# Hybrid block: retention and latent-attention heads, output projection, gated norm, MLP

A Trainium2 kernel in raw Bass, and a series of changes to it. Each change is traced through the code, then its result is given.

The kernel runs one block in which retention heads and latent-attention heads work side by side, followed by an output projection, an MLP and a final norm. The sync engine streams weight chunks into four `raw` buffers; ACT rounds each chunk into `hi`, DVE puts the remainder into `lo`, and the PE multiplies both against split activations. Per head, the PE forms retention scores in `ps_x` and turned values in `ps_y`, DVE applies decay and removes the mean of the values, and ACT and DVE then normalise the result by its variance and gate it; GpSimd takes part of the elementwise products. Several SBUF buffers share addresses, such as `sq_lo` on `sq` and `sq_hi` on `rv`. Counted semaphores order every hand-over between the engines, most waits asking for a count derived from the head or chunk index.

## The inputs

The reference program's inputs, by name, type and shape:

~~~text
x: float32 [1, 256, 2048]
meta_tokens: float32 [16, 2048]
norm_mix_g: float32 [1, 2048]
w_in: float32 [1, 2048, 4928]
ret_out_g: float32 [1, 1024]
q_norm_g: float32 [1, 512]
w_uq: float32 [1, 512, 1536]
kv_norm_g: float32 [1, 256]
w_uk: float32 [1, 256, 1024]
w_uv: float32 [1, 256, 1024]
mla_out_g: float32 [1, 1024]
w_o: float32 [1, 2048, 2048]
norm_mlp_g: float32 [1, 2048]
w_up: float32 [1, 2048, 8192]
w_down: float32 [1, 8192, 2048]
final_norm_g: float32 [2048]
~~~

## The kernel

This version passes the check below. Parts that the changes do not touch are left out, as marked.

~~~python
from contextlib import ExitStack
import numpy as np
import concourse.bass as bass
from concourse import mybir
F32 = mybir.dt.float32
F32R = mybir.dt.float32r
ALU = mybir.AluOpType
ACT = mybir.ActivationFunctionType
AX = mybir.AxisListType
P = 128
D = 2048
FRAMES = 256
META = 16
TOK = META + FRAMES
CHUNK = 64
HEADS = 8
HD = 128
NOPE, ROPE = 128, 64
QL, KVL = 512, 256
DFF = 8192
EPS = 1e-6
KT = D // P
W = KT * P
RAWS = 4
PLAN = [("kv", 0), ("kv", 1), *(("cq", k) for k in range(QL // P)), ("kr", 0), ("V", 0)]
# ... lines 26 to 28 left out
CHUNK_OF = {name: c for c, name in enumerate(PLAN)}
BLOCK_OF = {name: b for b, name in enumerate(n for n in PLAN if n[0] not in "VM")}
HALF_OF = {name: w for w, name in enumerate(n for n in PLAN if n[0] in ("cq", "q", "gate"))}
LAST = ("gate", HEADS - 1)
C_GATE7 = CHUNK_OF[LAST]
C_WO, B_WO, W_WO = len(PLAN), len(BLOCK_OF), len(HALF_OF)
C_MLP, B_MLP, W_MLP = C_WO + KT, B_WO + KT, W_WO + KT
HALF_F = DFF // P // 2
TILES = FRAMES // P
GROUP = 512
GROUPS = D // GROUP
PER_CHUNK = W // GROUP
DOWN = HALF_F // PER_CHUNK
C_HALF = HALF_F + GROUPS * DOWN
B_HALF = HALF_F
C_END = C_MLP + 2 * C_HALF
WO_ORDER = [*range(HEADS - 1), *range(HEADS, 2 * HEADS), HEADS - 1]
POOL_TILE = 4
PIECES = ((0, 0, 2), (0, 2, 4), (1, 0, 4), (0, 4, 8), (1, 4, 8))
X_PARTS = ((0, 2), (2, 4), (4, 8), (8, 12), (12, 16))
ACT_SCALED = 1024
M_R, M_K = 2 * QL, 3 * QL
K_ID, K_CEN, K_ONE, K_DIST, K_MASK, K_LG, K_COSR, K_SINR, K_COSM, K_SINM, K_EPS, K_SEL = (
    0, 128, 256, 384, 896, 1312, 1320, 1592, 1864, 2136, 2432, 2433)
K_END = 2435
G_MIX, G_Q, G_KV, G_RET, G_MLA, G_MLP, G_FIN = 0, 16, 20, 22, 30, 38, 54
G_END = 70
TOKEN_TILES = ((0, P), (P, P), (2 * P, META))
Q0K, Q1K = META + P, TOK
SCORES = Q0K + Q1K
D_B, D_C, D_END = FRAMES, FRAMES + 192, 512
EVENTS = """hi_ready lo_ready chunk_used acc_read half_b
x_hi x_lo meta_pad ssx ss_x_ps ss_k_ps rx_sd rstdx cq_raw cq_sq cq_sum cq_hi cq_lo kv_var
kv_raw kv_sq kv_sum kv_sd kv_scaled kv_hi kv_lo kr_raw kr_z kr_hi kr_lo tables stat
col_ps fq_x fq_v fq_sd fq v_ps v_ready qr_ps kn_ps qn_hi qn_lo qr_sw qr_u qr_z qr_hi qr_lo kn_hi kn_lo
mla_s_ps mla_s mla_max mla_exp mla_inv mla_p pt_ps pt_m pt_f mla_o_ps mla_o mla_sq mla_ss mla_ss_ps mla_sd
mla_rstd mla_a mla_a_pool mla_hi mla_lo
rq_raw rq_sw rq_cos rq_sin rq_ready rk_raw rk_cos rk_sin rk_ready decay ret_s_ps ret_y_ps ret_s ret_v
ret_o_ps ret_o cen_ps cen ret_mu ones_r ret_sq ret_sq_hi ret_sq_lo var_ps ret_sd ret_inv ret_y ret_a ret_hi ret_lo
gate_raw gate_z gate_exp gate_den gate_inv gate
x_back wo_res ht_ps ht gfin m_hi m_lo h_sq h_ss h_ss_ps h_sd h_rstd
up_z up_r up_sq up_hi up_lo dn_ps dn_h fin_ss fin_g fin_pre fin_sd fin_rstd fin_act fin_dve stored
gains_landed consts_landed table_in
w_0a w_0b w_0c w_1a w_1c part_hi part_lo""".split()
def hymba_block(nc, w_in, w_o, w_up, w_down, x_all, x_frames, gains_in, consts_in, gfin_in, out):
    ctx = ExitStack()
    with ctx:
        sem = {n: ctx.enter_context(nc.semaphore(n)) for n in EVENTS}
        raw_landed = [ctx.enter_context(nc.semaphore(f"raw_landed{i}")) for i in range(RAWS)]
        x_part = [ctx.enter_context(nc.semaphore(f"x_part{i}")) for i in range(len(X_PARTS))]
        at = (nc.sbuf_base + 31) // 32 * 32
        arena = ctx.enter_context(nc.sbuf_tensor("arena", [P, (nc.sbuf_usable_end - at) // 4 - 16], F32))
        here = [at]
        def place(name, shape, dt=F32):
            t = nc.alloc_sbuf_tensor_at(name, [P] + shape, dt, offset=here[0])
            size = 4
            for n in shape:
                size *= n
            here[0] += (size + 31) // 32 * 32
            return t
        raw = [place(f"raw{i}", [W]) for i in range(RAWS)]
        hi = [place(f"hi{i}", [W], F32R) for i in range(2)]
        lo = [place(f"lo{i}", [W], F32R) for i in range(2)]
        xs = place("xs", [KT, 2 * TOK], F32R)
        hid_at = here[0]
        hid = place("hid", [HALF_F, 2 * TOK], F32R)
        rest_at = hid_at + HALF_F * 2 * FRAMES * 4
        here[0] = rest_at
        krs = place("krs", [2, 2, TOK], F32R)
        assert hid_at + HALF_F * 2 * TOK * 4 <= here[0]
        rv_at = here[0]
        rv = place("rv", [TOK])
        ret_s = place("ret_s", [D_END])
        fstat_at = here[0]
        rq = place("rq", [FRAMES])
        cen = place("cen", [FRAMES])
        gate = place("gate", [FRAMES])
        stats = place("stats", [6])
        fq_x = place("fq_x", [2])
        fq = place("fq", [2])
        res_at = here[0]
        res = place("res", [TILES, D])
        half_at = here[0]
        half_b = [place(f"half_b{i}", [FRAMES]) for i in range(2)]
        gains = place("gains", [G_END])
        consts = place("consts", [K_END])
        rstdx = place("rstdx", [TOK])
        sum_sq = place("sum_sq", [FRAMES])
        rstd = place("rstd", [FRAMES])
        sq_at = here[0]
        sq = place("sq", [FRAMES])
        z = place("z", [FRAMES])
        r = place("r", [FRAMES])
        t2 = place("t2", [FRAMES])
        ones_r = place("ones_r", [P], F32R)
        mu = place("mu", [3])
        assert here[0] <= nc.sbuf_usable_end
        here[0] = hid_at + 2 * KT * TOK * 4
        mla_o = place("mla_o", [HEADS, FRAMES])
        cq = place("cq", [QL // P, FRAMES])
        cqs = place("cqs", [QL // P, 2 * FRAMES], F32R)
        ckv = place("ckv", [KVL // P, TOK])
        ckvs = place("ckvs", [KVL // P, 2 * TOK], F32R)
        pt_f = place("pt_f", [3 * P])
        probs = place("probs", [SCORES])
# ... lines 134 to 169 left out
        kr_z = place("kr_z", [2, TOK])
        assert here[0] <= res_at + TILES * D * 4
        here[0] = half_at
        fin_sq = place("fin_sq", [GROUP])
        here[0] = fstat_at
        fin_ss = place("fin_ss", [TILES, GROUPS])
        fin_pre = place("fin_pre", [TILES])
        fin_sd = place("fin_sd", [TILES])
        fin_rstd = place("fin_rstd", [TILES])
        here[0] = rv_at
        sq_hi = place("sq_hi", [FRAMES], F32R)
        here[0] = sq_at
        sq_lo = place("sq_lo", [FRAMES], F32R)
        def bank(name):
            return ctx.enter_context(nc.psum_tensor(name, [P, 512], F32))
        acc = [bank(f"acc{i}") for i in range(2)]
        ps_qn, ps_qr, ps_kn, ps_v, ps_x, ps_y = (bank(n) for n in ("ps_qn", "ps_qr", "ps_kn", "ps_v", "ps_x", "ps_y"))
        turned = (ps_qn, ps_qr)
        down_acc = ((ps_kn, ps_v), (ps_qn, ps_qr))
        gfin = consts[:, K_DIST:K_DIST + D]
        ident = consts[:, K_ID:K_ID + P]
        center = consts[:, K_CEN:K_CEN + P]
# ... lines 192 to 200 left out
        def gain(col):
            return gains[:, bass.ds(col, 1)]
        def halves(t, c, part):
            return t[c % 2][:, part * W // 2:(part + 1) * W // 2]
        def raw_half(c, part):
            return raw[c % RAWS][:, part * W // 2:(part + 1) * W // 2]
        block = ctx.enter_context(nc.Block())
        @block.sync
        def _(sp):
            def load(src, c, more=0):
                if c >= RAWS:
                    sp.wait_ge(sem["lo_ready"], 2 * (c - RAWS) + 2 + 2 * more)
                sp.dma_start(raw[c % RAWS][:], src).then_inc(raw_landed[c % RAWS], 16)
            def piece(c, a, b, landed):
                sp.dma_start(raw[c][:, a * P:b * P], w_in[c, :, a * P:b * P]).then_inc(landed, 16)
            def x_load(n):
                a, b = X_PARTS[n]
                sp.dma_start(x_in[:, a:b, :], x_all[:, a:b, :]).then_inc(x_part[n], 16)
# ... lines 219 to 239 left out
            sp.wait_ge(sem["mla_o_ps"], HEADS)
            sp.wait_ge(sem["ret_o_ps"], HEADS)
            sp.dma_start(h_res[:], x_frames).then_inc(sem["x_back"], 16)
            with sp.Fori(1, KT // 4) as i:
# ... lines 244 to 265 left out
        def _(pe):
            def mm(o, l, m, start=True, stop=True):
                return pe.matmul(o, l, m, start=start, stop=stop)
# ... lines 269 to 288 left out
            def x_wide(k):
                return xs[:, k, :].rearrange("p (a t) -> p a t", a=2)[:, :, META:]
            def x_hi(k):
                return xs[:, k, META:TOK]
            def inside(steps):
                return lambda k: steps[k]() if k in steps else None
# ... lines 295 to 313 left out
            def first_pair():
                for n, (c, k0, k1) in enumerate(PIECES):
                    pe.wait_ge(sem["part_lo"], n + 1)
                    for k in range(k0, k1):
                        if c == 0:
                            pe.wait_ge(sem["x_lo"], k + 1)
                        m = narrow_step(c, k, c)
                    if c == 0 and k1 == 8:
                        m.then_inc(sem["chunk_used"], 1)
                for c in range(2):
                    pe.wait_ge(sem["lo_ready"], 2 * c + 2)
                    for k in range(8, KT):
                        if c == 0:
                            pe.wait_ge(sem["x_lo"], k + 1)
                        m = narrow_step(c, k, c)
                        if c == 1 and k == 8:
                            m.then_inc(sem["chunk_used"], 1)
                    m.then_inc(sem["chunk_used"], 1)
            def frames(name, ready=None):
                wide(CHUNK_OF[name], BLOCK_OF[name], x_wide, x_hi, ready=ready)
# ... lines 334 to 399 left out
            def mla_turn(h):
# ... lines 401 to 404 left out
                pe.transpose(ps_v[0:META, 0:P], probs[:, P:P + META], ident)
                pe.transpose(ps_v[0:META, P:2 * P], probs[:, Q0K + 2 * P:], ident).then_inc(sem["pt_ps"], 1)
            def mla_values(h):
                pe.wait_ge(sem["pt_f"], h + 1)
# ... lines 409 to 413 left out
                mm(ps_qn[:, 3 * CHUNK:FRAMES], v_all[0:META, 2, col], pt_m[0:META, 3 * CHUNK:], False,
                   True).then_inc(sem["mla_o_ps"], 1)
            def ret_scores(g):
                p = min((g + 1) // 2, HEADS // 2 - 1)
                pe.wait_ge(sem["rq_ready"], g + 1)
                pe.wait_ge(sem["rk_ready"], g + 1)
                pe.wait_ge(sem["acc_read"], BLOCK_OF["v", g] + 1)
                pe.wait_ge(sem["qn_lo"], p + 1)
                if g:
                    pe.wait_ge(sem["ret_sd"], g)
                mm(ps_x[:, 0:D_B], rk[:, 0:P], rq[:])
                mm(ps_x[:, D_B:D_C], rk[:, P:2 * P], rq[:, CHUNK:])
                mm(ps_x[0:META, D_C:], rk[:, 2 * P:], rq[:, 3 * CHUNK:]).then_inc(sem["ret_s_ps"], 1)
                pe.transpose(ps_y[:, 0:P], rv[:, 0:P], ident)
                pe.transpose(ps_y[:, P:2 * P], rv[:, P:2 * P], ident)
                pe.transpose(ps_y[0:META, 2 * P:3 * P], rv[:, 2 * P:], ident).then_inc(sem["ret_y_ps"], 1)
            def ret_values(g):
                p = min((g + 1) // 2, HEADS // 2 - 1)
                pe.wait_ge(sem["ret_s"], 2 * g + 2)
                pe.wait_ge(sem["ret_v"], 2 * g + 2)
                pe.wait_ge(sem["qr_sw"], 2 * p + 2)
                pe.wait_ge(sem["qr_u"], 2 * p + 2)
                mm(ps_qr[:, 0:FRAMES], ret_v[:, 0:P], ret_s[:, 0:D_B], True, False)
                mm(ps_qr[:, CHUNK:FRAMES], ret_v[:, P:2 * P], ret_s[:, D_B:D_C], False, False)
                mm(ps_qr[:, 3 * CHUNK:FRAMES], ret_v[0:META, 2 * P:], ret_s[0:META, D_C:], False,
                   True).then_inc(sem["ret_o_ps"], 1)
            def ret_var(g):
                pe.wait_ge(sem["ones_r"], 1)
                pe.wait_ge(sem["ret_sq_hi"], g + 1)
                pe.wait_ge(sem["ret_sq_lo"], g + 1)
                mm(ps_y[:, 0:FRAMES], ones_r[:], sq_lo[:], True, False)
                mm(ps_y[:, 0:FRAMES], ones_r[:], sq_hi[:], False, True).then_inc(sem["var_ps"], 1)
            first_pair()
            frames(("cq", 0))
            frames(("cq", 1))
            pe.wait_ge(sem["consts_landed"], 16)
            pe.wait_ge(sem["ssx"], 8)
            mm(ps_x[:, 0:TOK], ones, x_sq[:, 0, :]).then_inc(sem["ss_x_ps"], 1)
            for n in range(TILES):
                mm(ps_y[:, n:n + 1], x_sq[:, 0, META + n * P:META + n * P + P], ones[:, 0:1])
            pe.wait_ge(sem["kv_sum"], 1)
            mm(ps_v[:, 0:TOK], ones, kv_sq[:, 0, :]).then_inc(sem["ss_k_ps"], 1)
            frames(("cq", 2))
            frames(("cq", 3))
# ... lines 458 to 479 left out
            def mla_total():
                pe.wait_ge(sem["mla_ss"], HEADS)
                mm(ps_kn[:, 0:FRAMES], ones, sum_sq[:]).then_inc(sem["mla_ss_ps"], 1)
            frames(LAST, ready=inside({
                3: lambda: ret_scores(HEADS - 1), 7: mla_total, 13: lambda: ret_values(HEADS - 1)}))
            def hid_wide(k):
                return hid[:, k, :].rearrange("p (a t) -> p a t", a=2)[:, :, META:]
            def hid_hi(k):
                return hid[:, k, META:TOK]
            def wo_block(j, **more):
                wide(C_WO + j, B_WO + j, lambda k: hid_wide(WO_ORDER[k]), lambda k: hid_hi(WO_ORDER[k]), **more)
            def mixed(k, j):
# ... lines 492 to 494 left out
                if tile < HEADS:
                    pe.wait_ge(sem["ret_lo"], tile + 1)
                else:
                    pe.wait_ge(sem["mla_lo"], tile - HEADS + 1)
# ... lines 499 to 515 left out
                def m_parts(k):
                    pe.wait_ge(sem["m_lo"], k + 1)
                def up(j, more=0, ready=None):
                    wide(c0 + j, b0 + j, x_wide, x_hi, more, more, ready=ready)
# ... lines 520 to 570 left out
        def _(act):
            def copy(o, i):
                return act.activation(o, i, ACT.Copy)
# ... lines 574 to 580 left out
            def b_copy(c, w, more=0):
                act.wait_ge(sem["chunk_used"], 2 * c + 2 + 2 * more)
                return copy(half_b[w % 2][:], acc_of[0][:, FRAMES:]).then_inc(sem["half_b"], 1)
# ... lines 584 to 593 left out
            act.wait_ge(sem["meta_pad"], 1)
            copy(cen[:], sum_sq[:]).then_inc(sem["table_in"], 1)
            def piece_hi(c, a, b, landed):
                act.wait_ge(landed, 16)
                return copy(hi[c][:, a * P:b * P], raw[c][:, a * P:b * P])
# ... lines 599 to 603 left out
            def x_square(n):
                act.activation(x_sq[:, 4 * n:4 * n + 4, :], x_in[:, 4 * n:4 * n + 4, :],
                               ACT.Square).then_inc(sem["ssx"], 1)
            piece_hi(0, 0, 2, sem["w_0a"]).then_inc(sem["part_hi"], 1)
            act.wait_ge(sem["gains_landed"], 16)
# ... lines 609 to 627 left out
            act.wait_ge(sem["acc_read"], 2)
            act.activation(kv_sq[:], ckv[:], ACT.Square).then_inc(sem["kv_sq"], 1)
            def wide_of(name):
                wide_block(CHUNK_OF[name], BLOCK_OF[name], HALF_OF[name])
            def cq_block(k):
                wide_of(("cq", k))
                act.wait_ge(sem["acc_read"], BLOCK_OF["cq", k] + 1)
                act.activation(cq_sq[:, k, :], cq[:, k, :], ACT.Square).then_inc(sem["cq_sq"], 1)
                act.activation(cqs[:, k, 0:FRAMES], cq[:, k, :], ACT.Identity,
                               scale=gain(G_Q + k)).then_inc(sem["cq_hi"], 1)
# ... lines 638 to 644 left out
            act.wait_ge(sem["kv_scaled"], 2)
            copy(ckvs[:, :, 0:TOK], ckv[:]).then_inc(sem["kv_hi"], 1)
            cq_block(3)
            def crossed(name, plain, swapped_):
                c, a = CHUNK_OF[name], acc[BLOCK_OF[name] % 2]
                split_hi(c + 2, 0)
                act.wait_ge(sem["chunk_used"], 2 * c + 2)
                copy(plain[:], a[:, 0:TOK])
                copy(swapped_[0:64, :], a[64:128, 0:TOK])
                copy(swapped_[64:128, :], a[0:64, 0:TOK]).then_inc(sem["acc_read"], 1)
                split_hi(c + 2, 1)
            crossed(("kr", 0), zk, swk)
            act.wait_ge(sem["kr_z"], 2)
            copy(krs[:, :, 0, :], kr_z[:]).then_inc(sem["kr_hi"], 1)
            copy(ones_r[:], ones).then_inc(sem["ones_r"], 1)
            act.wait_ge(sem["fq_v"], 1)
            act.activation(fq[:], fq_x[:], ACT.Sqrt, scale=float(NOPE + ROPE)).then_inc(sem["fq_sd"], 1)
            def v_read(n):
                tile, g = n % 3, n // 3
                t0, tn = TOKEN_TILES[tile]
                act.wait_ge(sem["v_ps"], n + 1)
                copy(v_all[0:tn, tile, g * GROUP:(g + 1) * GROUP], v_banks[n][0:tn, :]).then_inc(sem["v_ready"], 1)
            for n in range(3):
                v_read(n)
            split_hi(CHUNK_OF["V", 0] + 2, 0)
            split_hi(CHUNK_OF["V", 0] + 2, 1)
            def mla_round_in(p):
                c = CHUNK_OF["M", p]
                split_hi(c + 2, 0)
                if p == 0:
                    act.wait_ge(sem["kr_lo"], 1)
                copy(qn[:, 0, :], ps_x[:]).then_inc(sem["qn_hi"], 1)
                act.wait_ge(sem["qr_ps"], p + 1)
                copy(qr_s[0:64, :], ps_qr[64:128, 0:FRAMES]).then_inc(sem["qr_sw"], 1)
                copy(qr_s[64:128, :], ps_qr[0:64, 0:FRAMES]).then_inc(sem["qr_sw"], 1)
                act.wait_ge(sem["kn_ps"], p + 1)
                copy(kn[:, 0, 0, :], ps_kn[:, 0:TOK]).then_inc(sem["kn_hi"], 1)
                act.wait_ge(sem["chunk_used"], 2 * c + 2)
                copy(kn[:, 1, 0, :], ps_v[:, 0:TOK]).then_inc(sem["kn_hi"], 1)
                split_hi(c + 2, 1)
                act.wait_ge(sem["qr_z"], p + 1)
                copy(qr[:, 0, :], qr_u[:]).then_inc(sem["qr_hi"], 1)
            def q_block(h):
                wide_of(("q", h))
                act.wait_ge(sem["acc_read"], BLOCK_OF["q", h] + 1)
                copy(swq[0:64, :], zq[64:128, :]).then_inc(sem["rq_sw"], 1)
                copy(swq[64:128, :], zq[0:64, :]).then_inc(sem["rq_sw"], 1)
            def v_block(h):
                c = CHUNK_OF["v", h]
                split_hi(c + 2, 0)
                split_hi(c + 2, 1)
# ... lines 696 to 700 left out
            def mla_turned(h):
                act.wait_ge(sem["pt_ps"], h + 1)
                copy(pt_m[0:META, :], ps_v[0:META, 0:FRAMES]).then_inc(sem["pt_m"], 1)
            def mla_square(h):
                act.wait_ge(sem["mla_o"], h + 1)
                act.activation(t2[:], mla_o[:, h, :], ACT.Square).then_inc(sem["mla_sq"], 1)
            def ret_decay(g):
                if g:
                    act.wait_ge(sem["ret_s"], 2 * g)
                act.activation(decay[:], dist, ACT.Exp, scale=consts[:, K_LG + g:K_LG + g + 1]).then_inc(sem["decay"], 1)
            def ret_out(g):
                act.wait_ge(sem["ret_o_ps"], g + 1)
                copy(cen[:], ps_qr[:, 0:FRAMES]).then_inc(sem["cen"], 1)
                act.activation(sq[:], ps_qr[:, 0:FRAMES], ACT.Square).then_inc(sem["ret_sq"], 1)
                act.activation(sq_hi[:], ps_qr[:, 0:FRAMES], ACT.Square).then_inc(sem["ret_sq_hi"], 1)
            def ret_root(g):
                act.wait_ge(sem["var_ps"], g + 1)
                act.activation(z[:], ps_y[:, 0:FRAMES], ACT.Sqrt, bias=eps, scale=1.0 / HD).then_inc(sem["ret_sd"], 1)
            def ret_round(g):
                act.wait_ge(sem["ret_a"], g + 1)
                copy(hid[:, g, META:TOK], cen[:]).then_inc(sem["ret_hi"], 1)
            def gate_exp(g):
                act.wait_ge(sem["gate_z"], g + 1)
                act.activation(gate[:], gate_z[:], ACT.Exp, scale=-1.0).then_inc(sem["gate_exp"], 1)
# ... lines 725 to 747 left out
            act.wait_ge(sem["mla_ss_ps"], 1)
            act.activation(rstd[:], ps_kn[:, 0:FRAMES], ACT.Sqrt, bias=eps, scale=1.0 / (HEADS * HD)).then_inc(sem["mla_sd"], 1)
            def mla_round(k):
                if k < POOL_TILE:
# ... lines 752 to 769 left out
            def wo_block(j, j0, more=0):
                wide_block(C_WO + j0, B_WO + j0, W_WO + j0, more)
                act.wait_ge(sem["acc_read"], B_WO + j0 + 1 + more)
                act.activation(sq[:], h_res[:, j, :], ACT.Square).then_inc(sem["h_sq"], 1)
                act.activation(xs[:, j, META:TOK], h_res[:, j, :], ACT.Identity,
                               scale=gain(G_MLP + j)).then_inc(sem["m_hi"], 1)
            def turned_read(n):
                act.wait_ge(sem["ht_ps"], n + 1)
                for t in range(TILES):
                    copy(res[:, t, n * GROUP:(n + 1) * GROUP], turned[t][:]).then_inc(sem["ht"], 1)
            for j in range(KT):
                wo_block(j, j)
# ... lines 782 to 826 left out
        def _(dve):
            def tt(o, a, b, op):
                return dve.tensor_tensor(o, a, b, op)
            def split_lo(c, part, more=0):
                if c >= C_END:
                    return
                dve.wait_ge(sem["hi_ready"], 2 * c + part + 1 + 2 * more)
                tt(halves(lo, c, part), raw_half(c, part), halves(hi, c, part).bitcast(F32),
                   ALU.subtract).then_inc(sem["lo_ready"], 1)
            def sum_ab(o, b, w, wmore=0):
                dve.wait_ge(sem["half_b"], w + 1 + wmore)
                return tt(o, acc[b % 2][:, 0:FRAMES], half_b[w % 2][:], ALU.add)
# ... lines 839 to 843 left out
            def piece_lo(c, a, b, done, count):
                dve.wait_ge(sem[done], count)
                q = slice(a * P, b * P)
                return tt(lo[c][:, q], raw[c][:, q], hi[c][:, q].bitcast(F32), ALU.subtract)
            def x_rests(n):
                for k in range(*X_PARTS[n]):
                    x_rest(k)
            def x_sum(n, step):
                dve.wait_ge(sem["ssx"], step)
                tt(x_sq[:, 0:n, :], x_sq[:, 0:n, :], x_sq[:, n:2 * n, :], ALU.add).then_inc(sem["ssx"], 1)
            def kv_read(c):
                dve.wait_ge(sem["chunk_used"], 2 * c + 2)
                dve.tensor_copy(ckv[:, c, :], acc[c % 2][:, 0:TOK]).then_inc(sem["acc_read"], 1)
# ... lines 857 to 881 left out
            def cq_block(k):
# ... lines 883 to 889 left out
                else:
                    dve.wait_ge(sem["cq_sum"], k)
                    tt(cq_ss[:], cq_ss[:], cq_sq[:, k, :], ALU.add).then_inc(sem["cq_sum"], 1)
                dve.wait_ge(sem["cq_hi"], k + 1)
                dve.scalar_tensor_tensor(out=cqs[:, k, FRAMES:], in0=cq[:, k, :], scalar=gain(G_Q + k),
                                         in1=cqs[:, k, 0:FRAMES].bitcast(F32), op0=ALU.mult,
                                         op1=ALU.subtract).then_inc(sem["cq_lo"], 1)
            cq_block(0)
            cq_block(1)
# ... lines 899 to 914 left out
            dve.wait_ge(sem["kv_hi"], 1)
            tt(ckvs[:, :, TOK:], ckv[:], ckvs[:, :, 0:TOK].bitcast(F32), ALU.subtract).then_inc(sem["kv_lo"], 1)
            dve.wait_ge(sem["consts_landed"], 16)
            tt(cos_r, cos_r, rstdx[:], ALU.mult).then_inc(sem["tables"], 1)
# ... lines 919 to 922 left out
            dve.wait_ge(sem["acc_read"], BLOCK_OF["kr", 0] + 1)
            tt(kr_t[:], zk[:], cos_m, ALU.mult).then_inc(sem["kr_raw"], 1)
            tt(kr_s[:], swk[:], sin_m, ALU.mult).then_inc(sem["kr_raw"], 1)
            dve.wait_ge(sem["kr_raw"], 2)
            tt(kr_t[:], kr_t[:], kr_s[:], ALU.add).then_inc(sem["kr_raw"], 1)
            dve.wait_ge(sem["kr_raw"], 3)
            tt(kr_t[:], kr_t[:], rstdx[:], ALU.mult).then_inc(sem["kr_raw"], 1)
# ... lines 930 to 933 left out
            dve.wait_ge(sem["col_ps"], 1)
            dve.tensor_scalar(fq_x[:], ps_y[:, 0:2], EPS / D, EPS * EPS, ALU.mult, ALU.add).then_inc(sem["fq_x"], 1)
            dve.wait_ge(sem["fq_x"], 1)
            dve.scalar_tensor_tensor(out=fq_x[:], in0=ps_y[:, 2:4], scalar=1.0 / QL, in1=fq_x[:], op0=ALU.mult,
                                     op1=ALU.add).then_inc(sem["fq_v"], 1)
            split_lo(c + 2, 1)
            dve.wait_ge(sem["kr_hi"], 1)
            tt(krs[:, :, 1, :], kr_z[:], krs[:, :, 0, :].bitcast(F32), ALU.subtract).then_inc(sem["kr_lo"], 1)
            dve.wait_ge(sem["fq_sd"], 1)
            dve.reciprocal(fq[:], fq[:]).then_inc(sem["fq"], 1)
            def v_read(n):
                tile, g = n % 3, n // 3
                t0, tn = TOKEN_TILES[tile]
                if n < 5:
                    dve.wait_ge(sem["v_ps"], n + 1)
                else:
                    dve.wait_ge(sem["chunk_used"], 2 * CHUNK_OF["V", 0] + 2)
                dve.tensor_copy(v_all[0:tn, tile, g * GROUP:(g + 1) * GROUP],
                                v_banks[n][0:tn, :]).then_inc(sem["v_ready"], 1)
            for n in range(3, 6):
                v_read(n)
            split_lo(CHUNK_OF["V", 0] + 2, 0)
            split_lo(CHUNK_OF["V", 0] + 2, 1)
            def mla_rest_in(p):
                c = CHUNK_OF["M", p]
                split_lo(c + 2, 0)
                dve.wait_ge(sem["qn_hi"], p + 1)
                tt(qn[:, 1, :], ps_x[:], qn[:, 0, :].bitcast(F32), ALU.subtract).then_inc(sem["qn_lo"], 1)
                dve.wait_ge(sem["qr_sw"], 2 * p + 2)
                tt(qr_u[:], ps_qr[:, 0:FRAMES], cos_m[:, META:], ALU.mult).then_inc(sem["qr_u"], 1)
                tt(qr_s[:], qr_s[:], sin_m[:, META:], ALU.mult).then_inc(sem["qr_u"], 1)
                dve.wait_ge(sem["qr_u"], 2 * p + 2)
                tt(qr_u[:], qr_u[:], qr_s[:], ALU.add).then_inc(sem["qr_z"], 1)
                for j in range(2):
                    dve.wait_ge(sem["kn_hi"], 2 * p + j + 1)
                    tt(kn[:, j, 1, :], (ps_kn, ps_v)[j][:, 0:TOK], kn[:, j, 0, :].bitcast(F32),
                       ALU.subtract).then_inc(sem["kn_lo"], 1)
                split_lo(c + 2, 1)
                dve.wait_ge(sem["qr_hi"], p + 1)
                tt(qr[:, 1, :], qr_u[:], qr[:, 0, :].bitcast(F32), ALU.subtract).then_inc(sem["qr_lo"], 1)
            def q_sum(h):
                c = CHUNK_OF["q", h]
# ... lines 976 to 978 left out
            def q_rope(h):
                dve.wait_ge(sem["rq_sw"], 2 * h + 2)
                tt(swq[:], swq[:], sin_r[:, META:], ALU.mult).then_inc(sem["rq_sin"], 1)
                dve.wait_ge(sem["rq_sin"], h + 1)
                dve.wait_ge(sem["rq_cos"], h + 1)
                tt(rq[:], rq[:], swq[:], ALU.add).then_inc(sem["rq_ready"], 1)
            def k_rope(h):
                c = CHUNK_OF["k", h]
                split_lo(c + 2, 0)
                dve.wait_ge(sem["acc_read"], BLOCK_OF["k", h] + 1)
                tt(swk[:], swk[:], sin_r, ALU.mult).then_inc(sem["rk_sin"], 1)
                split_lo(c + 2, 1)
                dve.wait_ge(sem["rk_sin"], h + 1)
                dve.wait_ge(sem["rk_cos"], h + 1)
                tt(rk[:], rk[:], swk[:], ALU.add).then_inc(sem["rk_ready"], 1)
            def v_norm(h):
                c, b = CHUNK_OF["v", h], BLOCK_OF["v", h]
                split_lo(c + 2, 0)
                dve.wait_ge(sem["chunk_used"], 2 * c + 2)
                tt(rv[:], acc[b % 2][:, 0:TOK], rstdx[:], ALU.mult).then_inc(sem["acc_read"], 1)
                split_lo(c + 2, 1)
            def mla_softmax(h):
                dve.wait_ge(sem["mla_s_ps"], h + 1)
                if h == 0:
                    dve.wait_ge(sem["fq"], 1)
                for n, (c0, keys) in enumerate(((0, Q0K), (Q0K, Q1K))):
                    dve.scalar_tensor_tensor(out=probs[:, c0:c0 + keys], in0=ps_qn[:, c0:c0 + keys], scalar=fq[:, n:n + 1],
                                             in1=mask[:, c0:c0 + keys], op0=ALU.mult, op1=ALU.add).then_inc(sem["mla_s"], 1)
                for n, (c0, keys) in enumerate(((0, Q0K), (Q0K, Q1K))):
                    dve.wait_ge(sem["mla_s"], 2 * h + n + 1)
                    dve.tensor_reduce(stats[:, n:n + 1], probs[:, c0:c0 + keys], AX.X, ALU.max,
                                      negate=True).then_inc(sem["mla_max"], 1)
            def mla_norm(h):
                dve.wait_ge(sem["mla_exp"], 2 * h + 2)
                dve.reciprocal(stats[:, 4:6], stats[:, 2:4]).then_inc(sem["mla_inv"], 1)
                dve.wait_ge(sem["mla_inv"], h + 1)
                for n, (c0, keys) in enumerate(((0, Q0K), (Q0K, Q1K))):
                    dve.tensor_scalar(probs[:, c0:c0 + keys], probs[:, c0:c0 + keys], stats[:, 4 + n:5 + n], None,
                                      ALU.mult).then_inc(sem["mla_p"], 1)
            def mla_turned(h):
                dve.wait_ge(sem["pt_ps"], h + 1)
                dve.tensor_copy(pt_f[:], ps_kn[:, 0:3 * P]).then_inc(sem["pt_f"], 1)
            def mla_out(h):
                dve.wait_ge(sem["mla_o_ps"], h + 1)
                dve.tensor_copy(mla_o[:, h, :], ps_qn[:, 0:FRAMES]).then_inc(sem["mla_o"], 1)
            def ret_in(g):
                dve.wait_ge(sem["decay"], g + 1)
                dve.wait_ge(sem["ret_s_ps"], g + 1)
                scale = float(HD ** -0.5)
                def decayed(o, i, d):
                    dve.scalar_tensor_tensor(out=o, in0=i, scalar=scale, in1=d, op0=ALU.mult,
                                             op1=ALU.mult).then_inc(sem["ret_s"], 1)
                decayed(ret_s[:, 0:D_C], ps_x[:, 0:D_C], decay[:, 0:D_C])
                decayed(ret_s[0:META, D_C:], ps_x[0:META, D_C:], decay[0:META, D_C:])
                dve.wait_ge(sem["ret_y_ps"], g + 1)
                frames_v = ps_y[:, 0:2 * P].rearrange("p (n d) -> p n d", n=2)
                dve.tensor_reduce(mu[:, 0:2], frames_v, AX.X, ALU.add).then_inc(sem["ret_mu"], 1)
                dve.tensor_reduce(mu[0:META, 2:3], ps_y[0:META, 2 * P:3 * P], AX.X, ALU.add).then_inc(sem["ret_mu"], 1)
                dve.wait_ge(sem["ret_mu"], 2 * g + 1)
                dve.scalar_tensor_tensor(out=ret_v[:, 0:2 * P].rearrange("p (n d) -> p n d", n=2),
                                         in0=mu[:, 0:2].unsqueeze(2).broadcast_to([P, 2, P]), scalar=-1.0 / HD,
                                         in1=frames_v, op0=ALU.mult, op1=ALU.add).then_inc(sem["ret_v"], 1)
                dve.wait_ge(sem["ret_mu"], 2 * g + 2)
                dve.scalar_tensor_tensor(out=ret_v[0:META, 2 * P:], in0=mu[0:META, 2:3].broadcast_to([META, P]),
                                         scalar=-1.0 / HD, in1=ps_y[0:META, 2 * P:3 * P], op0=ALU.mult,
                                         op1=ALU.add).then_inc(sem["ret_v"], 1)
            def ret_sq_rest(g):
                dve.wait_ge(sem["ret_sq"], g + 1)
                dve.wait_ge(sem["ret_sq_hi"], g + 1)
                tt(sq_lo[:], sq[:], sq_hi[:].bitcast(F32), ALU.subtract).then_inc(sem["ret_sq_lo"], 1)
            def ret_norm(g):
                dve.wait_ge(sem["ret_sd"], g + 1)
                dve.reciprocal(r[:], z[:]).then_inc(sem["ret_inv"], 1)
                dve.wait_ge(sem["ret_inv"], g + 1)
                tt(r[:], cen[:], r[:], ALU.mult).then_inc(sem["ret_y"], 1)
                dve.wait_ge(sem["ret_y"], g + 1)
                dve.wait_ge(sem["gate"], g + 1)
                dve.scalar_tensor_tensor(out=cen[:], in0=r[:], scalar=gain(G_RET + g), in1=gate[:], op0=ALU.mult,
                                         op1=ALU.mult).then_inc(sem["ret_a"], 1)
            def ret_rest(g):
                dve.wait_ge(sem["ret_hi"], g + 1)
                tt(hid[:, g, TOK + META:], cen[:], hid[:, g, META:TOK].bitcast(F32), ALU.subtract).then_inc(sem["ret_lo"], 1)
            def gate_sum(g):
                c = CHUNK_OF["gate", g]
# ... lines 1063 to 1065 left out
            def gate_inv(g):
                dve.wait_ge(sem["gate_exp"], g + 1)
                dve.tensor_scalar(gate[:], gate[:], 1.0, None, ALU.add).then_inc(sem["gate_den"], 1)
                dve.wait_ge(sem["gate_den"], g + 1)
                dve.reciprocal(gate[:], gate[:]).then_inc(sem["gate_inv"], 1)
            for h in range(HEADS):
                if h % 2 == 0:
                    mla_rest_in(h // 2)
                if h:
                    gate_sum(h - 1)
                    ret_in(h - 1)
                    gate_inv(h - 1)
                q_sum(h)
                mla_softmax(h)
                q_rope(h)
                mla_norm(h)
                if h:
                    ret_sq_rest(h - 1)
                k_rope(h)
                mla_turned(h)
                if h:
                    ret_norm(h - 1)
                v_norm(h)
                mla_out(h)
                if h:
                    ret_rest(h - 1)
            g = HEADS - 1
# ... lines 1093 to 1096 left out
            def mla_scale(k):
                tt(mla_o[:, k, :], mla_o[:, k, :], rstd[:], ALU.mult).then_inc(sem["mla_a"], 1)
            def mla_rest(k):
                dve.wait_ge(sem["mla_hi"], k + 1)
                dve.scalar_tensor_tensor(out=hid[:, HEADS + k, TOK + META:], in0=mla_o[:, k, :], scalar=gain(G_MLA + k),
                                         in1=hid[:, HEADS + k, META:TOK].bitcast(F32), op0=ALU.mult,
                                         op1=ALU.subtract).then_inc(sem["mla_lo"], 1)
            for k in range(POOL_TILE):
                mla_scale(k)
            split_lo(C_GATE7 + 2, 0)
            sum_ab(gate_z[:], BLOCK_OF[LAST], HALF_OF[LAST]).then_inc(sem["acc_read"], 1)
            mla_rest(0)
            ret_sq_rest(g)
            mla_rest(1)
            mla_rest(2)
            mla_rest(3)
            dve.wait_ge(sem["gate_exp"], HEADS)
            dve.wait_ge(sem["ret_sd"], HEADS)
            dve.scalar_tensor_tensor(out=gate[:], in0=gate[:], scalar=1.0, in1=z[:], op0=ALU.add,
                                     op1=ALU.mult).then_inc(sem["gate_den"], 1)
            dve.wait_ge(sem["gate_den"], HEADS)
            dve.reciprocal(r[:], gate[:]).then_inc(sem["ret_inv"], 1)
            mla_rest(4)
            dve.wait_ge(sem["ret_inv"], HEADS)
            dve.wait_ge(sem["gate"], HEADS)
            dve.scalar_tensor_tensor(out=cen[:], in0=cen[:], scalar=gain(G_RET + g), in1=r[:], op0=ALU.mult,
                                     op1=ALU.mult).then_inc(sem["ret_a"], 1)
            mla_rest(5)
            mla_rest(6)
# ... lines 1126 to 1128 left out
            def residual(n, b, res_ready):
                dve.wait_ge(res_ready[0], res_ready[1])
                tt(h_res[:, n, :], acc[b % 2][:, 0:FRAMES], t2[:], ALU.add).then_inc(sem["acc_read"], 1)
            def wo_block(j, j0, m=0):
                split_lo(C_WO + j0 + 2, 0, m)
# ... lines 1134 to 1136 left out
                dve.scalar_tensor_tensor(out=xs[:, j, TOK + META:], in0=h_res[:, j, :], scalar=gain(G_MLP + j),
                                         in1=xs[:, j, META:TOK].bitcast(F32), op0=ALU.mult,
                                         op1=ALU.subtract).then_inc(sem["m_lo"], 1)
            with dve.Fori(0, KT // 4) as i:
                for j in range(4):
                    wo_block(4 * i + j, j, 4 * i)
            for half in range(2):
                c0, b0, w0 = C_MLP + half * C_HALF, B_MLP + half * B_HALF, W_MLP + half * B_HALF
                def up(n, j0, m=0, root=False):
# ... lines 1146 to 1155 left out
                    dve.wait_ge(sem["up_hi"], n + 1 + half * HALF_F)
                    tt(hid[:, n, TOK + META:], sq[:], hid[:, n, META:TOK].bitcast(F32), ALU.subtract).then_inc(sem["up_lo"], 1)
                for j in range(4):
                    up(j, j, root=half == 0 and j == 0)
# ... lines 1160 to 1163 left out
                def group_add(g, t):
                    part = res[:, t, g * GROUP:(g + 1) * GROUP]
                    tt(part, down_acc[g % 2][t][:], part, ALU.add).then_inc(sem["dn_h"], 1)
                def group_gain(g):
                    dve.wait_ge(sem["gfin"], 16)
# ... lines 1169 to 1203 left out
            def tt(o, a, b, op):
                return pool.tensor_tensor(o, a, b, op)
            pool.memset(sum_sq[:], 0.0).then_inc(sem["meta_pad"], 1)
            def q_cos(h):
                pool.wait_ge(sem["acc_read"], BLOCK_OF["q", h] + 1)
                tt(rq[:], zq[:], cos_r[:, META:], ALU.mult).then_inc(sem["rq_cos"], 1)
            def k_cos(h):
                pool.wait_ge(sem["acc_read"], BLOCK_OF["k", h] + 1)
                tt(rk[:], zk[:], cos_r, ALU.mult).then_inc(sem["rk_cos"], 1)
            def mla_sum(h):
                pool.wait_ge(sem["mla_sq"], h + 1)
                tt(sum_sq[:], sum_sq[:], t2[:], ALU.add).then_inc(sem["mla_ss"], 1)
            def gate_norm(g):
                pool.wait_ge(sem["acc_read"], BLOCK_OF["gate", g] + 1)
                tt(gate_z[:], gate_z[:], rstdx[:, META:], ALU.mult).then_inc(sem["gate_z"], 1)
            def gate_mul(g):
                pool.wait_ge(sem["gate_inv"], g + 1)
                tt(gate[:], gate_z[:], gate[:], ALU.mult).then_inc(sem["gate"], 1)
# ... lines 1222 to 1238 left out
            def res_sum(n, w, wm, done):
                pool.wait_ge(sem["half_b"], w + 1 + wm)
                tt(t2[:], half_b[w % 2][:], h_res[:, n, :], ALU.add).then_inc(done, 1)
# ... lines 1242 to 1258 left out
    def distance(keys, queries):
        k, q = keys[:, None], queries[None, :]
        seen = k // CHUNK <= q // CHUNK
        return np.where(seen, np.abs(q - k), 1e6).astype(f)
# ... lines 1263 to 1266 left out
    def additive(queries, keys):
        seen = keys[None, :] // CHUNK <= queries[:, None] // CHUNK
        return np.where(seen, 0.0, -3e38).astype(f)
# ... lines 1270 to 1273 left out
    def angles(dim):
        return pos[None, :] / 10000.0 ** (np.arange(0, dim, 2)[:, None] / dim)
# ... lines 1276 to 1285 left out
def blocks(w):
    k, n = w.shape
    return w.reshape(k // P, P, n // P, P).transpose(2, 1, 0, 3).reshape(n // P, P, k)
def rows(w):
    return w.reshape(-1, P, w.shape[1]).transpose(1, 0, 2)
def pairs(a, b):
    n = ROPE // 2
    return np.concatenate([a[:, :n], b[:, :n], a[:, n:], b[:, n:]], 1)
def kernel(x, meta_tokens, norm_mix_g, w_in, ret_out_g, q_norm_g, w_uq, kv_norm_g, w_uk, w_uv, mla_out_g, w_o,
# ... lines 1295 to 1304 left out
    def latent(h):
        parts = [uq[:, h, :NOPE], uq[:, h + 1, :NOPE], pairs(uq[:, h, NOPE:], uq[:, h + 1, NOPE:]), uk[:, h], uk[:, h + 1]]
        return np.concatenate([rows(m).reshape(P, -1) for m in parts], 1)
# ... lines 1308 to 1325 left out
    aps = {n: nc.dram_tensor(n, v.shape, mybir.dt.from_np(v.dtype), kind="ExternalInput").ap() for n, v in ins.items()}
    aps["out"] = nc.dram_tensor("out", (P, TILES, D), F32, kind="ExternalOutput").ap()
# ... lines 1328 to 1331 left out
~~~

## The check

Each version is built for the chip and then run in the instruction-level simulator with its race detector on. The run must end, and the outputs must be finite and agree with the reference within bounds. A version can fail by a data race (a PSUM bank conflict among them), a semaphore race, a deadlock, NaN or inf, wrong values, a read of memory that it has not written, or a refusal by the build. The simulator fills memory that was never written with NaN and refuses most reads of bytes that still belong to an earlier tile.

## Change 1, to the kernel above

~~~diff
--- before.py
+++ after.py
@@ -712,7 +712,6 @@
                 act.wait_ge(sem["ret_o_ps"], g + 1)
                 copy(cen[:], ps_qr[:, 0:FRAMES]).then_inc(sem["cen"], 1)
                 act.activation(sq[:], ps_qr[:, 0:FRAMES], ACT.Square).then_inc(sem["ret_sq"], 1)
-                act.activation(sq_hi[:], ps_qr[:, 0:FRAMES], ACT.Square).then_inc(sem["ret_sq_hi"], 1)
             def ret_root(g):
                 act.wait_ge(sem["var_ps"], g + 1)
                 act.activation(z[:], ps_y[:, 0:FRAMES], ACT.Sqrt, bias=eps, scale=1.0 / HD).then_inc(sem["ret_sd"], 1)
@@ -959,8 +958,9 @@
                 split_lo(c + 2, 0)
                 dve.wait_ge(sem["qn_hi"], p + 1)
                 tt(qn[:, 1, :], ps_x[:], qn[:, 0, :].bitcast(F32), ALU.subtract).then_inc(sem["qn_lo"], 1)
+                dve.wait_ge(sem["qr_ps"], p + 1)
+                tt(qr_u[:], ps_qr[:, 0:FRAMES], cos_m[:, META:], ALU.mult).then_inc(sem["qr_u"], 1)
                 dve.wait_ge(sem["qr_sw"], 2 * p + 2)
-                tt(qr_u[:], ps_qr[:, 0:FRAMES], cos_m[:, META:], ALU.mult).then_inc(sem["qr_u"], 1)
                 tt(qr_s[:], qr_s[:], sin_m[:, META:], ALU.mult).then_inc(sem["qr_u"], 1)
                 dve.wait_ge(sem["qr_u"], 2 * p + 2)
                 tt(qr_u[:], qr_u[:], qr_s[:], ALU.add).then_inc(sem["qr_z"], 1)
~~~

The change drops the activation that writes `sq_hi` and increments `ret_sq_hi`, and lets the DVE's cosine multiply of `ps_qr` wait on `qr_ps` instead of `qr_sw`. Two things are to be checked: whether the DVE's read of `ps_qr` in `mla_rest_in` is ordered as needed against the ACT copies into `qr_s`, and whether every wait on `ret_sq_hi` in `ret_sq_rest` and `ret_var` is reached.

In `mla_round_in(p)` ACT raises `qn_hi`, waits `act.wait_ge(sem["qr_ps"], p + 1)`, then reads `ps_qr[64:128, 0:FRAMES]` and `ps_qr[0:64, 0:FRAMES]`, each copy adding one to `qr_sw`. The last waits ahead of the DVE's multiply are now those on `qn_hi` and `qr_ps`. The first covers ACT up to its copy into `qn`; the second is the very count that releases ACT's two copies. `ps_qr` is `[P, 512]` in F32, one 2048-byte bank, and the multiply reads partitions 0-127 of it. At p = 0 both engines can read that bank in the same quadrants at once. The Trainium skill's PSUM page counts a ScalarE read beside a VectorE read as a collision, which corrupts reads on the chip.

`ret_sq_hi` rose by one per head at the dropped activation, while `ret_sq_rest` and `ret_var` still ask for `g + 1`: 0 against 1 for head 0. This second fault is met later, because the DVE calls `mla_rest_in(0)` in trip h = 0 and `ret_sq_rest(0)` only in trip h = 1. The unordered read of `ps_qr` breaks first.

Verdict: it fails with a data race.

Result: the version failed with a data race.

~~~text
PsumBankConflict: PSUM bank conflict (core 0): DVE READ(ps_qr) and the earlier Activation READ(ps_qr) both use PSUM bank 3, partitions 0-31, and nothing orders them: the earlier instruction is Activation instruction #75 and engine DVE is only synchronized with Activation instructions through #73. Two engines may not access one 2048-byte PSUM bank within the same 32-partition quadrant at the same time, reads included and whether or not their bytes overlap (here partitions 0-63 on Activation and 0-127 on DVE): the bank is one single-ported RAM per partition and the hardware does not arbitrate. On trn2 the NEFF runs to completion and NRT reports TRAINIUM_NC_ERROR_TYPE_PSUM_COLLISION (NRT_EXEC_COMPLETED_WITH_ERR, code 1004), a colliding read can return corrupted data and a colliding Activation or DVE write is mostly dropped; measured for every pairing of a PE write, an Activation read or write and a DVE read or write in one block, clean across quadrants and across banks. Order the two with a semaphore wait, or put them on different banks. (neuron-cc's scheduler fences such pairs, in a pass concourse does not run; Tile serializes the accesses to each PSUM bank.)
[cut]
~~~

## Change 2, to the kernel above

~~~diff
--- before.py
+++ after.py
@@ -64,7 +64,7 @@
 mla_s_ps mla_s mla_max mla_exp mla_inv mla_p pt_ps pt_m pt_f mla_o_ps mla_o mla_sq mla_ss mla_ss_ps mla_sd
 mla_rstd mla_a mla_a_pool mla_hi mla_lo
 rq_raw rq_sw rq_cos rq_sin rq_ready rk_raw rk_cos rk_sin rk_ready decay ret_s_ps ret_y_ps ret_s ret_v
-ret_o_ps ret_o cen_ps cen ret_mu ones_r ret_sq ret_sq_hi ret_sq_lo var_ps ret_sd ret_inv ret_y ret_a ret_hi ret_lo
+ret_o_ps ret_o cen_ps cen ret_sq var_ps ret_sd ret_inv ret_y ret_a ret_hi ret_lo
 gate_raw gate_z gate_exp gate_den gate_inv gate
 x_back wo_res ht_ps ht gfin m_hi m_lo h_sq h_ss h_ss_ps h_sd h_rstd
 up_z up_r up_sq up_hi up_lo dn_ps dn_h fin_ss fin_g fin_pre fin_sd fin_rstd fin_act fin_dve stored
@@ -96,7 +96,6 @@
         here[0] = rest_at
         krs = place("krs", [2, 2, TOK], F32R)
         assert hid_at + HALF_F * 2 * TOK * 4 <= here[0]
-        rv_at = here[0]
         rv = place("rv", [TOK])
         ret_s = place("ret_s", [D_END])
         fstat_at = here[0]
@@ -115,13 +114,10 @@
         rstdx = place("rstdx", [TOK])
         sum_sq = place("sum_sq", [FRAMES])
         rstd = place("rstd", [FRAMES])
-        sq_at = here[0]
         sq = place("sq", [FRAMES])
         z = place("z", [FRAMES])
         r = place("r", [FRAMES])
         t2 = place("t2", [FRAMES])
-        ones_r = place("ones_r", [P], F32R)
-        mu = place("mu", [3])
         assert here[0] <= nc.sbuf_usable_end
         here[0] = hid_at + 2 * KT * TOK * 4
         mla_o = place("mla_o", [HEADS, FRAMES])
@@ -176,10 +172,6 @@
         fin_pre = place("fin_pre", [TILES])
         fin_sd = place("fin_sd", [TILES])
         fin_rstd = place("fin_rstd", [TILES])
-        here[0] = rv_at
-        sq_hi = place("sq_hi", [FRAMES], F32R)
-        here[0] = sq_at
-        sq_lo = place("sq_lo", [FRAMES], F32R)
         def bank(name):
             return ctx.enter_context(nc.psum_tensor(name, [P, 512], F32))
         acc = [bank(f"acc{i}") for i in range(2)]
@@ -424,9 +416,9 @@
                 mm(ps_x[:, 0:D_B], rk[:, 0:P], rq[:])
                 mm(ps_x[:, D_B:D_C], rk[:, P:2 * P], rq[:, CHUNK:])
                 mm(ps_x[0:META, D_C:], rk[:, 2 * P:], rq[:, 3 * CHUNK:]).then_inc(sem["ret_s_ps"], 1)
-                pe.transpose(ps_y[:, 0:P], rv[:, 0:P], ident)
-                pe.transpose(ps_y[:, P:2 * P], rv[:, P:2 * P], ident)
-                pe.transpose(ps_y[0:META, 2 * P:3 * P], rv[:, 2 * P:], ident).then_inc(sem["ret_y_ps"], 1)
+                mm(ps_y[:, 0:P], rv[:, 0:P], center)
+                mm(ps_y[:, P:2 * P], rv[:, P:2 * P], center)
+                mm(ps_y[0:META, 2 * P:3 * P], rv[:, 2 * P:], center).then_inc(sem["ret_y_ps"], 1)
             def ret_values(g):
                 p = min((g + 1) // 2, HEADS // 2 - 1)
                 pe.wait_ge(sem["ret_s"], 2 * g + 2)
@@ -438,11 +430,8 @@
                 mm(ps_qr[:, 3 * CHUNK:FRAMES], ret_v[0:META, 2 * P:], ret_s[0:META, D_C:], False,
                    True).then_inc(sem["ret_o_ps"], 1)
             def ret_var(g):
-                pe.wait_ge(sem["ones_r"], 1)
-                pe.wait_ge(sem["ret_sq_hi"], g + 1)
-                pe.wait_ge(sem["ret_sq_lo"], g + 1)
-                mm(ps_y[:, 0:FRAMES], ones_r[:], sq_lo[:], True, False)
-                mm(ps_y[:, 0:FRAMES], ones_r[:], sq_hi[:], False, True).then_inc(sem["var_ps"], 1)
+                pe.wait_ge(sem["ret_sq"], g + 1)
+                mm(ps_y[:, 0:FRAMES], ones, sq[:]).then_inc(sem["var_ps"], 1)
             first_pair()
             frames(("cq", 0))
             frames(("cq", 1))
@@ -656,7 +645,6 @@
             crossed(("kr", 0), zk, swk)
             act.wait_ge(sem["kr_z"], 2)
             copy(krs[:, :, 0, :], kr_z[:]).then_inc(sem["kr_hi"], 1)
-            copy(ones_r[:], ones).then_inc(sem["ones_r"], 1)
             act.wait_ge(sem["fq_v"], 1)
             act.activation(fq[:], fq_x[:], ACT.Sqrt, scale=float(NOPE + ROPE)).then_inc(sem["fq_sd"], 1)
             def v_read(n):
@@ -712,7 +700,6 @@
                 act.wait_ge(sem["ret_o_ps"], g + 1)
                 copy(cen[:], ps_qr[:, 0:FRAMES]).then_inc(sem["cen"], 1)
                 act.activation(sq[:], ps_qr[:, 0:FRAMES], ACT.Square).then_inc(sem["ret_sq"], 1)
-                act.activation(sq_hi[:], ps_qr[:, 0:FRAMES], ACT.Square).then_inc(sem["ret_sq_hi"], 1)
             def ret_root(g):
                 act.wait_ge(sem["var_ps"], g + 1)
                 act.activation(z[:], ps_y[:, 0:FRAMES], ACT.Sqrt, bias=eps, scale=1.0 / HD).then_inc(sem["ret_sd"], 1)
@@ -1031,21 +1018,8 @@
                 decayed(ret_s[:, 0:D_C], ps_x[:, 0:D_C], decay[:, 0:D_C])
                 decayed(ret_s[0:META, D_C:], ps_x[0:META, D_C:], decay[0:META, D_C:])
                 dve.wait_ge(sem["ret_y_ps"], g + 1)
-                frames_v = ps_y[:, 0:2 * P].rearrange("p (n d) -> p n d", n=2)
-                dve.tensor_reduce(mu[:, 0:2], frames_v, AX.X, ALU.add).then_inc(sem["ret_mu"], 1)
-                dve.tensor_reduce(mu[0:META, 2:3], ps_y[0:META, 2 * P:3 * P], AX.X, ALU.add).then_inc(sem["ret_mu"], 1)
-                dve.wait_ge(sem["ret_mu"], 2 * g + 1)
-                dve.scalar_tensor_tensor(out=ret_v[:, 0:2 * P].rearrange("p (n d) -> p n d", n=2),
-                                         in0=mu[:, 0:2].unsqueeze(2).broadcast_to([P, 2, P]), scalar=-1.0 / HD,
-                                         in1=frames_v, op0=ALU.mult, op1=ALU.add).then_inc(sem["ret_v"], 1)
-                dve.wait_ge(sem["ret_mu"], 2 * g + 2)
-                dve.scalar_tensor_tensor(out=ret_v[0:META, 2 * P:], in0=mu[0:META, 2:3].broadcast_to([META, P]),
-                                         scalar=-1.0 / HD, in1=ps_y[0:META, 2 * P:3 * P], op0=ALU.mult,
-                                         op1=ALU.add).then_inc(sem["ret_v"], 1)
-            def ret_sq_rest(g):
-                dve.wait_ge(sem["ret_sq"], g + 1)
-                dve.wait_ge(sem["ret_sq_hi"], g + 1)
-                tt(sq_lo[:], sq[:], sq_hi[:].bitcast(F32), ALU.subtract).then_inc(sem["ret_sq_lo"], 1)
+                dve.tensor_copy(ret_v[:, 0:2 * P], ps_y[:, 0:2 * P]).then_inc(sem["ret_v"], 1)
+                dve.tensor_copy(ret_v[0:META, 2 * P:], ps_y[0:META, 2 * P:3 * P]).then_inc(sem["ret_v"], 1)
             def ret_norm(g):
                 dve.wait_ge(sem["ret_sd"], g + 1)
                 dve.reciprocal(r[:], z[:]).then_inc(sem["ret_inv"], 1)
@@ -1079,8 +1053,6 @@
                 mla_softmax(h)
                 q_rope(h)
                 mla_norm(h)
-                if h:
-                    ret_sq_rest(h - 1)
                 k_rope(h)
                 mla_turned(h)
                 if h:
@@ -1106,7 +1078,6 @@
             split_lo(C_GATE7 + 2, 0)
             sum_ab(gate_z[:], BLOCK_OF[LAST], HALF_OF[LAST]).then_inc(sem["acc_read"], 1)
             mla_rest(0)
-            ret_sq_rest(g)
             mla_rest(1)
             mla_rest(2)
             mla_rest(3)
~~~

The change centers `rv` with matmuls against `center` instead of transposes and a DVE mean subtraction, and sums `sq` with one matmul in place of the `sq_hi`/`sq_lo` pair. Two things are to be checked: whether `ret_v` copied from `ps_y` equals the mean-subtracted transpose of `rv`, and whether `ret_sq` alone orders `ret_var`'s read of `sq` against all writes of `sq`.

`mm(ps_y[:, 0:P], rv[:, 0:P], center)` forms `rv.T @ center`. `center` is the 128 columns of `consts` at `K_CEN`; the lines that fill it are left out, and by its name it is the centering matrix, identity less 1/128, so entry (t, e) is rv[e, t] minus the mean of column t over HD = 128. The removed path summed the same 128 values into `mu` and added them times `-1.0 / HD`. The three matmuls fill columns 0-127, 128-255 and, on 16 partitions, 256-383; they complete in program order, and the last raises `ret_y_ps`. The two copies take exactly these ranges and add two to `ret_v`, which `ret_values` awaits at `2 * g + 2`.

`ret_out(g)` writes `sq` and raises `ret_sq` once per head; `ret_var(g)` waits for `g + 1`. The DVE's write through `sq_lo` is gone with `ret_sq_rest`. The next head's write needs `ret_o_ps` at g + 2, hence `ret_values(g + 1)`, `ret_in(g + 1)` and `ret_scores(g + 1)`. That last one waits for `ret_sd` at g + 1, which `ret_root(g)` raises after `var_ps`. The read of `sq` therefore ends before the overwrite. After head 7 the next printed write of `sq` is ACT's in `wo_block`, behind an `acc_read` count that the DVE raises only after its own wait for `ret_sd` at `HEADS`.

Verdict: it passes the check.

Result: the version passed the check.

## Change 3, to the kernel above

~~~diff
--- before.py
+++ after.py
@@ -424,9 +424,9 @@
                 mm(ps_x[:, 0:D_B], rk[:, 0:P], rq[:])
                 mm(ps_x[:, D_B:D_C], rk[:, P:2 * P], rq[:, CHUNK:])
                 mm(ps_x[0:META, D_C:], rk[:, 2 * P:], rq[:, 3 * CHUNK:]).then_inc(sem["ret_s_ps"], 1)
-                pe.transpose(ps_y[:, 0:P], rv[:, 0:P], ident)
-                pe.transpose(ps_y[:, P:2 * P], rv[:, P:2 * P], ident)
-                pe.transpose(ps_y[0:META, 2 * P:3 * P], rv[:, 2 * P:], ident).then_inc(sem["ret_y_ps"], 1)
+                mm(ps_y[:, 0:P], rv[:, 0:P], center)
+                mm(ps_y[:, P:2 * P], rv[:, P:2 * P], center)
+                mm(ps_y[0:META, 2 * P:3 * P], rv[:, 2 * P:], center).then_inc(sem["ret_y_ps"], 1)
             def ret_values(g):
                 p = min((g + 1) // 2, HEADS // 2 - 1)
                 pe.wait_ge(sem["ret_s"], 2 * g + 2)
~~~

The change replaces the three transposes of `rv` in `ret_scores` with matmuls against `center`, and keeps the mean subtraction through `mu` in `ret_in`. Two things are to be checked: whether subtracting `mu` from the product with `center` gives the same `ret_v` as before, and whether three matmuls that each start a group in `ps_y` leave all three column ranges intact for `ret_in`.

`mm(ps_y[:, 0:P], rv[:, 0:P], center)` gives `rv.T @ center`, and `center`, filled in lines left out, is by its name the centering matrix of width HD = 128, identity less 1/128. Each row of `ps_y` then already sums to zero over each 128-column range that was filled, up to rounding. `ret_in` reduces those rows into `mu` and adds `mu` times `-1.0 / HD`, which changes the rows by rounding only. Centering twice equals centering once, so `ret_v` keeps its values.

Each `mm` has `start=True` by default and writes its own range: columns 0-127, 128-255, and 256-383 on 16 partitions. All lie in one bank, so each later start clears flags over columns already filled. By the Trainium skill's PSUM page such a start clears the written bits and leaves the data. No matmul accumulates onto these ranges; the next printed writer, `ret_var`, begins with its own start. It waits for `ret_sq_lo`, which follows `ret_sq`, `ret_o_ps` and `ret_v` at `2 * g + 2`, so `ret_in` has finished reading. `ret_y_ps` sits on the third matmul, and matmuls complete in program order, so all three ranges are ready and intact.

Verdict: it passes the check.

Result: the version passed the check.
